# A change to a kernel

A Trainium2 kernel in Tile. Each change is traced through the code before it is run; then its result is given, and at the end why.

## The reference

~~~python
import jax, jax.numpy as jnp
from jax import lax
import numpy as np
D_MODEL = 1024
BATCH = 1
SEQ = 2048
DEPTH = 1
HEAD_A = 64
N_HEADS_A = 8
C_A = N_HEADS_A * HEAD_A
R_DECAY = 64
R_ICLR = 64
R_VRES = 32
GN_EPS = HEAD_A * 1e-5
C_B = 512
CONV_W = 3
C_C = 512
POOL_WINDOWS = (2, 4, 8, 16)
N_POOL_GROUPS = 4
G_C = C_C // N_POOL_GROUPS
N_BRANCH = 3
BRANCH_W = 512
NORM_EPS = 1e-6
N_RWKV_IN = 4 * C_A + R_DECAY + R_ICLR
N_CONV_IN = 4 * C_B
N_POOL_IN = 2 * C_C
N_GATE_IN = N_BRANCH * D_MODEL
N_IN = N_RWKV_IN + N_CONV_IN + N_POOL_IN + N_GATE_IN
kernel_name = 'hybrid_rwkv7_shortconv_pool_gated_parallel'
def rms_norm(x, g):
    xf = x.astype(jnp.float32)
    y = xf * lax.rsqrt(jnp.mean(xf * xf, axis=-1, keepdims=True) + NORM_EPS)
    return (y * g.astype(jnp.float32)).astype(x.dtype)
def token_shift(p, mu):
    p_prev = jnp.pad(p, ((0, 0), (1, 0), (0, 0)))[:, :-1]
    return p + (p_prev - p) * mu
def _rwkv7_step(state, inp):
    r_t, w_t, k_t, v_t, a_t, b_t = inp
    sa = jnp.einsum('bhvk,bhk->bhv', state, a_t)
    state = (state * w_t[:, :, None, :] + sa[..., None] * b_t[:, :, None, :]
             + v_t[..., None] * k_t[:, :, None, :])
    y_t = jnp.einsum('bhvk,bhk->bhv', state, r_t)
    return state, y_t
def rwkv7_branch(p_rwkv, w0, w_up, a0, a_up, k_k, k_a, r_k, gn_w, gn_b, v_first, vres):
    bsz, slen, _ = p_rwkv.shape
    dt = p_rwkv.dtype
    f32 = jnp.float32
    r, k, v, z, wd, ad = jnp.split(
        p_rwkv, [C_A, 2 * C_A, 3 * C_A, 4 * C_A, 4 * C_A + R_DECAY], axis=-1)
    w = -jax.nn.softplus(-(w0 + jnp.tanh(wd) @ w_up).astype(f32)) - 0.5
    v_layer = v
    if vres is not None:
        vd, v0, v_up = vres
        v = v + (v_first - v) * jax.nn.sigmoid(v0 + vd @ v_up)
    a = jax.nn.sigmoid(a0 + ad @ a_up)
    heads = lambda t: t.reshape(bsz, slen, N_HEADS_A, HEAD_A).astype(f32)
    kk = heads(k * k_k)
    kk = kk / jnp.maximum(jnp.sqrt(jnp.sum(kk * kk, axis=-1, keepdims=True)), 1e-12)
    k = k * (1 + (a - 1) * k_a)
    rh, kh, vh, ah = heads(r), heads(k), heads(v), heads(a)
    decay = heads(jnp.exp(-jnp.exp(w)))
    seq_major = lambda t: jnp.transpose(t, (1, 0, 2, 3))
    state0 = jnp.zeros((bsz, N_HEADS_A, HEAD_A, HEAD_A), f32)
    _, y = lax.scan(_rwkv7_step, state0,
                    (seq_major(rh), seq_major(decay), seq_major(kh), seq_major(vh),
                     seq_major(-kk), seq_major(kk * ah)))
    y = jnp.transpose(y, (1, 0, 2, 3))
    mean = jnp.mean(y, axis=-1, keepdims=True)
    var = jnp.mean(jnp.square(y - mean), axis=-1, keepdims=True)
    y = ((y - mean) * lax.rsqrt(var + GN_EPS)).reshape(bsz, slen, C_A)
    y = y * gn_w.astype(f32) + gn_b.astype(f32)
    bonus = jnp.sum(rh * kh * r_k.astype(f32), axis=-1, keepdims=True) * vh
    y = y + bonus.reshape(bsz, slen, C_A)
    out = y.astype(dt) * jax.nn.silu(z)
    return out, v_layer
def short_conv_branch(p_conv, conv_w):
    b, c, u, z = jnp.split(p_conv, 4, axis=-1)
    cu = c * u
    y = lax.conv_general_dilated(
        cu, conv_w[:, None, :], window_strides=(1,), padding=[(CONV_W - 1, 0)],
        dimension_numbers=('NWC', 'WIO', 'NWC'), feature_group_count=C_B)
    return b * y * jax.nn.silu(z)
def pool_branch(p_pool, pool_w, pool_scale):
    u, z = jnp.split(p_pool, 2, axis=-1)
    bsz, slen, _ = u.shape
    f32 = jnp.float32
    ug = u.reshape(bsz, slen, N_POOL_GROUPS, G_C).astype(f32)
    csum = jnp.cumsum(ug, axis=1)
    t = jnp.arange(1, slen + 1, dtype=f32)
    outs = []
    for gi, win in enumerate(POOL_WINDOWS):
        cg = csum[:, :, gi]
        prev = jnp.pad(cg, ((0, 0), (win, 0), (0, 0)))[:, :slen]
        cnt = jnp.minimum(t, float(win))[None, :, None]
        outs.append((cg - prev) / cnt - ug[:, :, gi])
    pooled = jnp.stack(outs, axis=2)
    mixed = jnp.einsum('bsgc,gcd->bsgd', pooled, pool_w.astype(f32)).reshape(bsz, slen, C_C)
    return (mixed * pool_scale.astype(f32)).astype(u.dtype) * jax.nn.silu(z)
def setup_inputs(seed: int = 0) -> dict:
    key = jax.random.key(seed)
    ks = iter(jax.random.split(key, 32))
    nrm = lambda shape, scale: scale * jax.random.normal(next(ks), shape, jnp.float32)
    uni = lambda shape, lo, hi: jax.random.uniform(next(ks), shape, jnp.float32, lo, hi)
    L = DEPTH
    Lv = DEPTH - 1
    return {
        'x': nrm((BATCH, SEQ, D_MODEL), 1.0),
        'pre_norm_w': 1.0 + nrm((L, D_MODEL), 0.1),
        'post_norm_w': 1.0 + nrm((L, D_MODEL), 0.1),
        'w_in': nrm((L, D_MODEL, N_IN), D_MODEL ** -0.5),
        'mu_shift': uni((L, N_RWKV_IN), 0.0, 1.0),
        'rwkv_w0': uni((L, C_A), -6.0, -1.0),
        'rwkv_w_up': nrm((L, R_DECAY, C_A), 0.1 * R_DECAY ** -0.5),
        'rwkv_a0': nrm((L, C_A), 0.1),
        'rwkv_a_up': nrm((L, R_ICLR, C_A), R_ICLR ** -0.5),
        'rwkv_k_k': 0.85 + nrm((L, C_A), 0.05),
        'rwkv_k_a': 1.0 + nrm((L, C_A), 0.05),
        'rwkv_r_k': nrm((L, N_HEADS_A, HEAD_A), 0.1),
        'rwkv_gn_w': 1.0 + nrm((L, C_A), 0.1),
        'rwkv_gn_b': nrm((L, C_A), 0.02),
        'vres_down': nrm((Lv, D_MODEL, R_VRES), D_MODEL ** -0.5),
        'vres_mu': uni((Lv, R_VRES), 0.0, 1.0),
        'vres_v0': nrm((Lv, C_A), 0.1),
        'vres_up': nrm((Lv, R_VRES, C_A), R_VRES ** -0.5),
        'conv_w': nrm((L, CONV_W, C_B), CONV_W ** -0.5),
        'pool_w': nrm((L, N_POOL_GROUPS, G_C, G_C), G_C ** -0.5),
        'pool_scale': 1.0 + nrm((L, C_C), 0.1),
        'w_branch': nrm((L, N_BRANCH, BRANCH_W, D_MODEL), BRANCH_W ** -0.5),
        'w_out': nrm((L, D_MODEL, D_MODEL), D_MODEL ** -0.5),
    }
def reference(x, pre_norm_w, post_norm_w, w_in, mu_shift, rwkv_w0, rwkv_w_up, rwkv_a0,
              rwkv_a_up, rwkv_k_k, rwkv_k_a, rwkv_r_k, rwkv_gn_w, rwkv_gn_b, vres_down,
              vres_mu, vres_v0, vres_up, conv_w, pool_w, pool_scale, w_branch, w_out):
    bsz, slen, _ = x.shape
    v_first = None
    for l in range(DEPTH):
        h = rms_norm(x, pre_norm_w[l])
        if l == 0:
            w_cat = w_in[l]
        else:
            w_cat = jnp.concatenate([w_in[l], vres_down[l - 1]], axis=1)
        p = h @ w_cat
        p_rwkv, p_conv, p_pool, p_gate = jnp.split(
            p[..., :N_IN],
            [N_RWKV_IN, N_RWKV_IN + N_CONV_IN, N_RWKV_IN + N_CONV_IN + N_POOL_IN], axis=-1)
        p_rwkv = token_shift(p_rwkv, mu_shift[l])
        if l == 0:
            vres = None
        else:
            vres = (token_shift(p[..., N_IN:], vres_mu[l - 1]), vres_v0[l - 1], vres_up[l - 1])
        y_a, v_layer = rwkv7_branch(p_rwkv, rwkv_w0[l], rwkv_w_up[l], rwkv_a0[l], rwkv_a_up[l],
                                    rwkv_k_k[l], rwkv_k_a[l], rwkv_r_k[l], rwkv_gn_w[l],
                                    rwkv_gn_b[l], v_first, vres)
        if l == 0:
            v_first = v_layer
        y_b = short_conv_branch(p_conv, conv_w[l])
        y_c = pool_branch(p_pool, pool_w[l], pool_scale[l])
        ys = jnp.stack([y_a, y_b, y_c], axis=0)
        proj = jnp.einsum('nbsc,ncd->nbsd', ys, w_branch[l])
        gates = jax.nn.sigmoid(p_gate.reshape(bsz, slen, N_BRANCH, D_MODEL))
        merged = jnp.einsum('bsnd,nbsd->bsd', gates, proj)
        out = merged @ w_out[l]
        x = x + rms_norm(out, post_norm_w[l])
    return x
_drawn_inputs = setup_inputs
def setup_inputs(seed=0):
    import zlib
    import numpy as np
    out = dict(_drawn_inputs(seed))
    spreads = {}
    factors = {'rwkv_w_up': 33.002, 'rwkv_a0': 4.165, 'rwkv_k_k': 8.262, 'rwkv_gn_b': 7.843}
    for name, (base, spread) in spreads.items():
        noise = np.random.default_rng([zlib.crc32(name.encode()), seed]).standard_normal(out[name].shape)
        drawn = base * np.exp(spread * noise) if base else spread * noise
        out[name] = __import__('jax').numpy.asarray(drawn.astype(out[name].dtype))
    for name, factor in factors.items():
        out[name] = (out[name] * factor).astype(out[name].dtype)
    return out
~~~

## The kernel

This version passes the check below. Parts that the changes do not touch are left out, as marked.

~~~python
import math
from contextlib import ExitStack
import concourse.bass as bass
import concourse.tile as tile
from concourse import mybir
from concourse.masks import make_identity
from concourse._compat import with_exitstack
F32 = mybir.dt.float32
F32R = mybir.dt.float32r
BF16 = mybir.dt.bfloat16
AF = mybir.ActivationFunctionType
ALU = mybir.AluOpType
AX = mybir.AxisListType
PSUM = bass.MemoryType.PSUM
P = 128
D = 1024
T = 2048
TH = 1024
BLK = 512
HK = 4
OPS = ("B11", "B21", "T2", "T1", "T3", "B22", "T4")
NB = TH // BLK
KT = D // P
C_A = 512
NCT = 4
N_RWKV = 4 * C_A + 128
OFF_CONV = N_RWKV
OFF_POOL = OFF_CONV + 4 * 512
OFF_GATE = OFF_POOL + 2 * 512
GN_EPS = 64 * 1e-5
NORM_EPS = 1e-6
WINDOWS = (2, 4, 8, 16)
DECAY = math.exp(-0.5)
V_MU = 0
V_W0 = 17
V_A0 = 21
V_KK = 25
V_KA = 29
V_RK = 33
V_GNW = 37
V_GNB = 41
V_CONV = 45
V_PS = 57
V_N = 61
@with_exitstack
def trunk_kernel(ctx, tc, x, pre_norm_w, post_norm_w, w_in, mu_shift, rwkv_w0, rwkv_w_up,
# ... lines 47 to 56 left out
    cst = ctx.enter_context(tc.tile_pool(name="cst", bufs=1))
    hp_ = ctx.enter_context(tc.tile_pool(name="hT", bufs=7))
    wp = ctx.enter_context(tc.tile_pool(name="wp", bufs=3))
    wk = ctx.enter_context(tc.tile_pool(name="wk", bufs=6))
    xp = ctx.enter_context(tc.tile_pool(name="xp", bufs=3))
    rp = ctx.enter_context(tc.tile_pool(name="rp", bufs=1))
    ps = ctx.enter_context(tc.tile_pool(name="ps", bufs=4, space=PSUM))
# ... lines 64 to 71 left out
    mD = tc.dram_tile([P, KT, T], F32, name="mD")
    hD = {o: tc.dram_tile([P, HK, BLK], F32, name=f"hD{o}") for o in OPS}
    wD = {o: tc.dram_tile([P, HK, BLK], F32, name=f"wD{o}") for o in OPS if o[0] == "T"}
    hR = {(0, 0): hD["B11"], (1, 0): hD["B21"], (1, 1): hD["B22"],
          (0, 1): tc.dram_tile([P, HK, BLK], F32, name="hDB12")}
    def mm_bank():
        return ps.tile([P, BLK], F32, tag="mm", name="mm")
    def rk_bank():
        return ps.tile([P, BLK], F32, tag="rk", name="rk")
    def work(name):
        return wk.tile([P, BLK + 16], F32, tag="wk", name=name)
    def bc(ap, axis, n):
        u = ap.unsqueeze(axis)
        shape = list(u.shape)
        shape[axis] = n
        return u.to_broadcast(shape)
    def half_of(h):
        return slice(h * 64, h * 64 + 64)
    last_x, last_lo = [None], [None]
    def load_x(j, n):
        xt = rp.tile([P, D], F32, tag=("XA", "BK", "GB", "BKs")[n % 4], name="xt")
        last_x[0] = sp.dma_start(xt, xT[j * P:(j + 1) * P, :]).ins
        return xt
    ident = cst.tile([P, P], F32, name="ident")
    make_identity(nc, ident)
    mhalf = cst.tile([P, 8], F32, name="mhalf")
    pool.memset(mhalf, -0.5)
    x0 = [load_x(0, 0), load_x(4, 1)]
    prow = rp.tile([KT, P], F32, tag="sb", name="prow")
    sp.dma_start(prow, pre_norm_w[0].rearrange("(n p) -> n p", p=P))
    x0 += [load_x(1, 2), load_x(5, 3)]
    pvec = cst.tile([P, KT], F32, name="pvec")
    vec = cst.tile([P, V_N], F32, name="vec")
    def vcol(c):
        return vec[:, c:c + 1]
    def wsplit(src):
        hi = wp.tile([P, HK, P], F32R, tag="wh", name="wh")
        act.copy(hi, src)
        lo = wp.tile([P, HK, P], F32R, tag="wl", name="wl")
        pool.tensor_tensor(lo, src, hi.bitcast(F32), ALU.subtract)
        return hi, lo
    def raw_piece(src):
        w = wp.tile([P, HK, P], F32, tag="ws", name="ws", bufs=5)
        sp.dma_start(w, src)
        return w
    def w_block(w, q, c):
        return w[q * BLK:(q + 1) * BLK, c:c + P].rearrange("(k p) n -> p k n", p=P)
    def load_w(w, c):
        return [wsplit(raw_piece(w_block(w, q, c))) for q in range(w.shape[0] // BLK)]
    def in_pair(ops, c1, c2, sink):
        return pair(ops, [w_block(w_in, q, c) for c in (c1, c2) for q in range(2)], sink)
    def product(bank, wt, op, start, stop=True):
        (hi, lo), (th, tl) = wt, op
        for k in range(HK):
            pe.matmul(bank, hi[:, k, :], th[k], start=start and k == 0, stop=False, skip_group_check=True)
            pe.matmul(bank, hi[:, k, :], tl[k], start=False, stop=False, skip_group_check=True)
            pe.matmul(bank, lo[:, k, :], th[k], start=False, stop=stop and k == HK - 1, skip_group_check=True)
    sums = [pool, pool, pool, pool]
    def pair(ops, blocks, sink):
# ... lines 131 to 139 left out
        s = wp.tile([P, HK, P], F32, tag="s", name="s", bufs=1)
# ... lines 141 to 200 left out
    def new_op(o):
        hi = hp_.tile([P, HK, BLK], F32R, tag="hh", name=f"h{o}")
        lo = hp_.tile([P, HK, BLK], F32R, tag="hl", name=f"l{o}")
        return [hi[:, k, :] for k in range(HK)], [lo[:, k, :] for k in range(HK)]
    def spare_op(o):
        hi = rp.tile([P, HK, BLK], F32R, tag="XA", name=f"h{o}")
        lo = [rp.tile([P, 2, BLK], F32R, tag=t, name=f"l{o}") for t in ("BK", "GB")]
        return [hi[:, k, :] for k in range(HK)], [lo[k // 2][:, k % 2, :] for k in range(HK)]
    def fill_op(op, k, t, eng):
        act.copy(op[0][k], t)
        eng.tensor_tensor(op[1][k], t, op[0][k].bitcast(F32), ALU.subtract)
    def normalise(xs, dg=None):
        ss = xp.tile([P, 4], F32, tag="ss", name="ss")
        for q, xt in enumerate(xs):
            act.activation(rk_bank(), xt, AF.Square, accum_out=ss[:, q:q + 1])
        rstd(ss)
        if dg is not None:
            dve.tensor_scalar(dg, ident, ss[:, 3:4], None, ALU.mult)
            return
        for xt in xs:
            dve.tensor_scalar(xt, xt, ss[:, 3:4], None, ALU.mult)
    def transposed(xt, q, o, dg=None):
        bank = rk_bank()
        for k in range(HK):
            ks = slice(k * P, (k + 1) * P)
            if dg is None:
                pe.transpose(bank[:, ks], xt[:, ks], ident)
            else:
                pe.matmul(bank[:, ks], xt[:, ks], dg, start=True, stop=True)
        dve.tensor_tensor(o.rearrange("p (k t) -> p k t", k=HK), bank.rearrange("p (k t) -> p k t", k=HK),
                          bc(pvec[:, q * HK:(q + 1) * HK], 2, P), ALU.mult)
    LO = [pool if c == "p" else dve for c in "pdpdppddddd"]
    def first_ops(x0):
        ops = {o: (hp_.tile([P, HK, BLK], F32R, tag="hh", name=f"h{o}"),
                   hp_.tile([P, HK, BLK], F32R, tag="hl", name=f"l{o}")) for o in OPS}
        xs = dict(zip((0, 4, 1, 5), x0))
        pps = rk_bank()
        pe.transpose(pps[:, :KT], prow, ident[0:KT, 0:KT])
        dve.tensor_copy(pvec, pps[:, :KT])
        tiles, diag = {}, {}
        def fetch(j):
            for b in range(2):
                jj = j + 4 * b
                xt = xs[jj] if jj in xs else load_x(jj, 2 * j + b)
                tiles[j, b] = [xt[:, q * BLK:(q + 1) * BLK] for q in range(2)]
                dg = diag[j, b] = rp.tile([P, P], F32, tag=("sa", "sc")[b], name="dg")
                normalise(tiles[j, b], dg)
        fetch(0)
        for j in range(4):
            B = {}
# ... lines 251 to 258 left out
            def put(o, t, eng):
                hi, lo = ops[o]
                t3 = t.rearrange("p (k t) -> p k t", k=HK)
                act.copy(hi[:, :, c0], t3)
                ins = eng.tensor_tensor(lo[:, :, c0], t3, hi[:, :, c0].bitcast(F32), ALU.subtract).ins
                if eng is pool:
                    last_lo[0] = ins
# ... lines 266 to 276 left out
            put("T4", t4, LO[6])
        return {o: ([h[:, k, :] for k in range(HK)], [l[:, k, :] for k in range(HK)]) for o, (h, l) in ops.items()}
    def stage_ops(half):
        for j in range(TH // P):
            t0 = half * TH + j * P
            b, c0 = divmod(j, BLK // P)
            xs = []
            for q in range(2):
                xt = work("xt")[:, :BLK]
                sp.dma_start(xt, xT[t0:t0 + P, q * BLK:(q + 1) * BLK])
                xs.append(xt)
            yield
            normalise(xs)
            yield
            for q in range(2):
                t = work("hB")[:, :BLK]
                transposed(xs[q], q, t)
                sp.dma_start(hR[q, b][:, :, c0 * P:(c0 + 1) * P], t.rearrange("p (k t) -> p k t", k=HK))
            yield
        yield from stage_sums(lambda q, b, k, cs: hR[q, b][:, k, cs], hD)
    def stage_sums(block, dst):
        for k in range(2 * HK):
            k, cs = k // 2, slice(k % 2 * 256, k % 2 * 256 + 256)
            B = {}
            for q in range(2):
                t = work("hB")
                for b in range(2):
                    B[q, b] = t[:, b * 256:(b + 1) * 256]
                    sp.dma_start(B[q, b], block(q, b, k, cs))
            yield
            for o, out_, a, b in (("T1", B[0, 0], B[0, 1], B[0, 0]), ("T3", B[0, 1], B[1, 1], B[0, 1]),
                                  ("T2", B[1, 1], B[1, 1], B[0, 0]), ("T4", B[1, 0], B[1, 0], B[1, 1])):
                dve.tensor_tensor(out_, a, b, ALU.subtract)
                sp.dma_start(dst[o][:, k, cs], out_)
            yield
    class Lazy(dict):
        def __init__(self, order, load, ahead):
            self.order, self.load, self.ahead = list(order), load, ahead
        def __getitem__(self, o):
            while self.order and (o in self.order or self.ahead):
                if o not in self.order and len(self) - self.index(o) > self.ahead:
                    break
                n = self.order.pop(0)
                self[n] = self.load(n)
            return super().__getitem__(o)
        def index(self, o):
            return list(self).index(o)
    early = {}
    def prefetch_op(o, ks):
        for k in ks:
            t = early[o, k] = work("hB")[:, :BLK]
            sp.dma_start(t, hD[o][:, k, :])
    def load_op(o):
        op = new_op(o)
        for k in range(HK):
            if (o, k) not in early:
                prefetch_op(o, [k])
            fill_op(op, k, early[o, k], dve)
        return op
    def rstd(ss):
        pool.tensor_tensor(ss[:, 2:3], ss[:, 0:1], ss[:, 1:2], ALU.add)
        pool.tensor_scalar(ss[:, 2:3], ss[:, 2:3], 1.0 / D, NORM_EPS, ALU.mult, ALU.add)
        pool.tensor_tensor(ss[:, 3:4], ss[:, 2:3], mhalf[:, 0:1], ALU.pow)
    def rwkv_cols(half, c, b, val):
        t0 = half * TH + b * BLK
        pm = work("pm")
        dve.tensor_copy(pm[:, 0:1], shc[:, c:c + 1])
        act.activation(pm[:, 1:BLK + 1], val, AF.Copy, scale=vcol(V_MU + c))
        dve.tensor_copy(shc[:, c:c + 1], pm[:, BLK:BLK + 1])
        sh = pm[:, 0:BLK]
        dve.scalar_tensor_tensor(sh, val, omu[:, c:c + 1], sh, ALU.mult, ALU.add)
        kind, i = divmod(c, NCT)
        if kind == 4:
            act.activation(sh[0:64], sh[0:64], AF.Tanh)
            return sh
        if kind == 3:
            sh = silu2(sh)
        sp.dma_start((rD, kD, vD, zD)[kind][:, i, t0:t0 + BLK], sh)
    def rwkv_pair(half, h, c):
        later = []
        def sink(e, b, val, _):
            if (e, b) == (1, 1):
                later.append(val)
                return
            rwkv_cols(half, c + e, b, val)
            if e == 1:
                rwkv_cols(half, c + 1, 1, later[0])
        yield from in_pair(h, c * P, (c + 1) * P, sink)
    def rwkv_single(half, h, c):
        up = wp.tile([P, HK, P], F32, tag="ws", name="up", bufs=5)
        for n, w in enumerate((rwkv_w_up, rwkv_a_up)):
            sp.dma_start(up[half_of(n)], w[0].rearrange("k (i n) -> k i n", i=NCT))
        uh, ul = wsplit(up)
        def sink(b, val):
            t0 = half * TH + b * BLK
            sh = rwkv_cols(half, c, b, val)
            th, tl = [wp.tile([P, HK, P], F32R, tag=t, name=t).rearrange("p k n -> p (k n)") for t in ("wh", "wl")]
            act.copy(th, sh)
            dve.tensor_tensor(tl, sh, th.bitcast(F32), ALU.subtract)
            def products():
                for n, bias in enumerate((hw0, ha0)):
                    ns = half_of(n)
                    for i in range(NCT):
                        bank = mm_bank()
                        pe.matmul(bank, uh[ns, i, :], th[ns], start=True, stop=False)
                        pe.matmul(bank, uh[ns, i, :], tl[ns], start=False, stop=False)
                        pe.matmul(bank, ul[ns, i, :], th[ns], start=False, stop=True)
                        o = work("lo")[:, :BLK]
                        act.activation(o, bank, AF.Tanh, bias=bias[:, i:i + 1], scale=0.5)
                        sp.dma_start(loraD[n][:, i, t0:t0 + BLK], o)
                    yield
            return products()
        yield from single(h, c * P, sink)
    def el(name):
        return rp.tile([P, 8, 65], F32, tag="e", name=name, bufs=10)
    def flat(t):
        return t.rearrange("p a b -> p (a b)")[:, :BLK]
    def it(t):
        return flat(t).rearrange("p (i t) -> p i t", i=NCT)
    def ct(t):
        return flat(t).rearrange("p (a t) -> p a t", t=64)
    def c4(ap):
        return ap.rearrange("p (i c) t -> p i c t", c=2)
    def group_loads(g):
        ts = [el(n) for n in ("r", "k", "v", "sw", "ta")]
        for n, d in ((1, kD), (3, loraD[0]), (4, loraD[1]), (2, vD), (0, rD)):
            sp.dma_start(it(ts[n]), d[:, :, g * P:(g + 1) * P])
        return ts
    def group_keys(ts):
        k, kk, sq = ts[1], el("kk"), el("sq")
        dve.tensor_tensor(it(kk), it(k), bc(vec[:, V_KK:V_KK + 4], 2, P), ALU.mult)
        act.activation(flat(sq), flat(kk), AF.Square)
        return ts + [kk, sq]
    def rwkv_groups(gs):
        head = group_loads(gs[0])
        yield 1
        head = group_keys(head)
        yield 2
        for g in gs:
            head = yield from rwkv_group(g, head, g + 1 if g + 1 in gs else None)
    def rwkv_group(g, head, following):
        t0 = g * P
        r, k, v, sw, ta, kk, sq = head
        bs = rk_bank()
        for i in range(NCT):
            pe.matmul(bs[:, 2 * i:2 * i + 2], it(sq)[:, i], blockones[:, 0:P:64], start=True, stop=True)
        bv = rk_bank()
        for i in range(NCT):
            pe.transpose(bv[:, i * P:(i + 1) * P], it(v)[:, i], ident)
        bvv = bv.rearrange("p (i h v) -> p h i v", i=NCT, h=2)
        dve.tensor_scalar(flat(sw), flat(sw), 1.0, None, ALU.add)
        S = el("S")
        dve.tensor_tensor_scan(flat(S), smask, flat(sw), 0.0, ALU.mult, ALU.add)
        m = rp.tile([P, 3, 8], F32, tag="gst", name="gst")
        rs = m[:, 2]
        rc = rs.rearrange("p (i c) -> p i c", c=2)
        bsv = bs[:, :8].rearrange("p (i h) -> p i h", h=2)
        for c in range(2):
            for h in range(2):
                dve.tensor_scalar(rc[half_of(h), :, c], bsv[half_of(c), :, h], 1e-24, None, ALU.max)
        dve.reciprocal(rs, rs)
        EG, EN = el("EG"), el("EN")
        pool.memset(EG[:, :, 0:1], 1.0)
        act.activation(EG[:, :, 1:65], ct(S), AF.Exp, scale=-0.5 * DECAY)
        act.activation(ct(EN), ct(S), AF.Exp, scale=0.5 * DECAY)
        for c in range(2):
            for h in range(2):
                for kind in range(2):
                    act.copy(stk[c][kind][half_of(1 - h), h], bvv[half_of(c), h])
        yield 1
        f = el("f")
        for i in range(NCT):
            dve.tensor_scalar(it(f)[:, i], it(ta)[:, i], hka[:, i:i + 1], hkb[:, i:i + 1], ALU.mult, ALU.add)
        dve.tensor_tensor(flat(f), flat(f), flat(k), ALU.mult)
        BK = rp.tile([P, 2 * NCT, P], F32, tag="BK", name="BK")
        for h in range(2):
            hs = half_of(h)
            dve.tensor_tensor(BK[hs, :, half_of(1 - h)], ct(f)[hs], ct(EN)[hs], ALU.mult)
        dve.scalar_tensor_tensor(flat(ta), flat(ta), 1.0, flat(kk), ALU.add, ALU.mult)
        for h in range(2):
            hs = half_of(h)
            dve.scalar_tensor_tensor(BK[hs, :, hs], ct(ta)[hs], 0.5, ct(EN)[hs], ALU.mult, ALU.mult)
        XA = rp.tile([P, 2, NCT, 2, P], F32, tag="XA", name="XA")
        for h in range(2):
            hs = half_of(h)
            dve.scalar_tensor_tensor(XA[hs, h, :, :, 0:64], c4(ct(kk))[hs], -1.0, c4(EG[:, :, 0:64])[hs],
                                     ALU.mult, ALU.mult)
            dve.tensor_tensor(XA[hs, h, :, :, 64:128], c4(ct(r))[hs], c4(EG[:, :, 1:65])[hs], ALU.mult)
        for i in range(NCT):
            dve.scalar_tensor_tensor(it(r)[:, i], it(r)[:, i], qrk[:, i:i + 1], it(f)[:, i], ALU.mult, ALU.mult)
        yield 3
        GB = rp.tile([P, 2, NCT, 2, 64], F32, tag="GB", name="GB")
        for c in range(2):
            for h in range(2):
                hs, os_ = half_of(h), half_of(1 - h)
                bg = rk_bank()
                for i in range(NCT):
                    pe.matmul(bg[:, i * P:(i + 1) * P], BK[hs, 2 * i + c, :],
                              XA[hs, h, i, c, :], start=True, stop=True)
                g3 = bg.rearrange("p (i t) -> p i t", i=NCT)
                g4, m3 = [t.rearrange("p (x t) -> p x t", t=64) for t in (bg, gmask)]
                dve.tensor_tensor(GB[hs, :, :, c, :], g4[hs].rearrange("p (i x) t -> p x i t", x=2), bc(m3[hs], 2, NCT),
                                  ALU.mult)
                dve.tensor_tensor(XA[os_, h, :, c, :], g3[os_], bc(gmask[os_, :], 1, NCT), ALU.mult)
            yield 1
        gn = GB[:, 0].rearrange("p i c t -> p (i c) t")
        dve.tensor_tensor(gn, gn, bc(rs, 2, 64), ALU.mult)
        quads = [(slice(q * 32, q * 32 + 32), slice(q % 2 * 32, q % 2 * 32 + 32)) for q in range(4)]
        nd = tc.dram_tile([4, 2 * NCT, 32, 32], F32, name=f"nd{g}")
        for q, (qs, bs_) in enumerate(quads):
            sp.dma_start(nd[q].rearrange("a s t -> s a t"), gn[qs, :, bs_])
        BKs = rp.tile([P, 2, 2 * NCT, 64], F32, tag="BKs", name="BKs")
        for n in range(2):
            bt = rk_bank()
            for a in range(NCT):
                pe.transpose(bt[:, a * P:a * P + P], BK[:, n * NCT + a, :], ident)
            act.copy(BKs[:, :, n * NCT:(n + 1) * NCT], bt.rearrange("p (a h k) -> p h a k", a=NCT, h=2))
            yield 1
        bb = rk_bank()
        pe.matmul(bb, blockones, flat(r), start=True, stop=True)
        dve.tensor_tensor(flat(v), bb, flat(v), ALU.mult)
        ndf = nd.rearrange("q a s t -> (q a) s t")
        NBt = rp.tile([P, 16, 16], F32, tag="BK", name="NB")
        for u in range(2):
            us = slice(u * 16, u * 16 + 16)
            for g2 in range(2):
                sp.dma_start(NBt[(2 * u + g2) * 32:(2 * u + g2) * 32 + 32], ndf[:, us, us])
        Tt = rp.tile([P, 8, 16], F32, tag="sa", name="Tt")
        tmp = rp.tile([P, 8, 16], F32, tag="sb", name="Ttmp")
        act.copy(Tt, tinit)
        for j in range(15):
            n = 15 - j
            dve.tensor_tensor(tmp[:, :, :n], bc(NBt[:, j, j + 1:], 1, 8), bc(Tt[:, :, j], 2, n), ALU.mult)
            dve.tensor_tensor(Tt[:, :, j + 1:], Tt[:, :, j + 1:], tmp[:, :, :n], ALU.add)
        tdf = td.rearrange("q a s t -> (q a) s t")
        for u in range(2):
            for g2 in range(2):
                c0 = u * 16 + g2 * 8
                sp.dma_start(tdf[:, c0:c0 + 8, u * 16:u * 16 + 16], Tt[(2 * u + g2) * 32:(2 * u + g2) * 32 + 32])
        for q, (qs, bs_) in enumerate(quads):
            sp.dma_start(TT[qs, :, bs_], td[q].rearrange("a s t -> s a t"))
        yield 8
        Td = rp.tile([P, 2 * NCT, 64], F32, tag="BK", name="Td")
        dve.transpose(Td.rearrange("p a t -> p (a t)"), TT.rearrange("p a t -> p (a t)"))
        bx = rk_bank()
        bxv = bx[:, :256].rearrange("p (a t) -> p a t", a=8)
        byv = bx[:, 256:].rearrange("p (a t) -> p a t", a=8)
        for q, (qs, bs_) in enumerate(quads):
            for a in range(2 * NCT):
                ks = slice(q * 32, q * 32 + 16)
                pe.matmul(bxv[qs, a], gn[ks, a, bs_], Td[ks, a, bs_], start=True, stop=True,
                          tile_position=(q * 32, q * 32))
        X = rp.tile([P, 2 * NCT, 32], F32, tag="sb", name="X")
        act.copy(X, bxv)
        yield 1.0
        for q, (qs, bs_) in enumerate(quads):
            for a in range(2 * NCT):
                pe.matmul(byv[qs, a], X[qs, a], TT[qs, a, bs_], start=True, stop=True, tile_position=(q * 32, q * 32))
        for q, (qs, bs_) in enumerate(quads):
            o = TT[q * 32:q * 32 + 16, :, q % 2 * 32 + 16:q % 2 * 32 + 32]
            i_ = byv[q * 32:q * 32 + 16, :, 16:32]
            if q % 2:
                act.copy(o, i_)
            else:
                dve.tensor_copy(o, i_)
        T1 = rp.tile([P, 2 * NCT, 32], F32, tag="sc", name="T1")
        for h in range(2):
            s0 = slice(h * 64, h * 64 + 32)
            dve.transpose(T1[s0].rearrange("p a t -> p (a t)"), TT[s0, :, 0:32])
        yield 1
        b1 = rk_bank()
        b1v = b1[:, :256].rearrange("p (a t) -> p a t", a=8)
        b2v = b1[:, 256:].rearrange("p (a t) -> p a t", a=8)
        M1 = rp.tile([P, 2 * NCT, 32], F32, tag="sb", name="M1")
        lowr = [(slice(h * 64, h * 64 + 32), slice(h * 64 + 32, h * 64 + 64)) for h in range(2)]
        for h, (s0, s1) in enumerate(lowr):
            for a in range(2 * NCT):
                pe.matmul(b1v[s1, a], gn[s0, a, 32:64], T1[s0, a], start=True, stop=True,
                          tile_position=(h * 64, h * 64 + 32))
            act.copy(M1[s1], b1v[s1])
        yield 1
        for h, (s0, s1) in enumerate(lowr):
            for a in range(2 * NCT):
                pe.matmul(b2v[s0, a], M1[s1, a], TT[s1, a, 32:64], start=True, stop=True,
                          tile_position=(h * 64 + 32, h * 64))
            act.copy(TT[s0, :, 32:64], b2v[s0])
        head = group_loads(following) if following else None
        by = [rk_bank()[:, :256].rearrange("p (i v) -> p i v", i=NCT) for _ in range(2)]
        ec = c4(EG)[:, :, :, 64]
        for c in range(2):
            SV, UV = stk[c]
            SN = stk[1 - c][0]
            br = rk_bank()
            r3 = br[:, :256].rearrange("p (i v) -> p i v", i=NCT)
            u3 = br[:, 256:].rearrange("p (i v) -> p i v", i=NCT)
# ... lines 572 to 574 left out
            R = rp.tile([P, NCT, 64], F32, tag="sa", name="R")
# ... lines 576 to 581 left out
            for h in range(2):
                hs = half_of(h)
                dve.tensor_tensor(UV[hs, h], u3[hs], bc(rc[hs, :, c], 2, 64), ALU.mult)
            yield 1
            bS = rk_bank()
            s3 = bS[:, :256].rearrange("p (i v) -> p i v", i=NCT)
            for i in range(NCT):
                for h in range(2):
                    pe.matmul(s3[half_of(h), i], BKs[:, h, 2 * i + c], UV[:, h, i], start=True, stop=True)
            tS = rp.tile([P, NCT, 64], F32, tag="sc", name="tS")
            for h in range(2):
                hs = half_of(h)
                dve.tensor_tensor(tS[hs], s3[hs], SV[hs, h], ALU.add)
                dve.tensor_tensor(SN[hs, h], tS[hs], bc(ec[hs, :, c], 2, 64), ALU.mult)
            yield 1
            for i in range(NCT):
                for h in range(2):
                    hs, y = half_of(h), by[h][half_of(c), i]
                    pe.matmul(y, XA[:, h, i, c, 64:128], SV[:, h, i], start=True, stop=False)
                    pe.matmul(y, GB[hs, 1, i, c], UV[hs, h, i], start=False, stop=True)
        m2 = m[:, 0].rearrange("p (i h) -> p h i", h=2)
        for h in range(2):
            dve.tensor_reduce(m2[:, h], by[h], AX.X, ALU.add)
        dve.tensor_scalar(m[:, 0], m[:, 0], -1.0 / 64, None, ALU.mult)
        d, q = el("d"), el("q")
        d4 = flat(d).rearrange("p (i h v) -> p h i v", i=NCT, h=2)
        for h in range(2):
            dve.tensor_tensor(d4[:, h], by[h], bc(m2[:, h], 2, 64), ALU.add)
        act.activation(flat(q), flat(d), AF.Square)
# ... lines 611 to 620 left out
        for i in range(NCT):
            pe.transpose(bt[:, i * P:(i + 1) * P], it(d)[:, i], ident)
        y = d
        for i in range(NCT):
# ... lines 625 to 631 left out
    def silu2(val):
        t = work("silu")[:, :BLK]
        act.activation(t, val, AF.Tanh, scale=0.5)
        dve.scalar_tensor_tensor(t, t, 1.0, val, ALU.add, ALU.mult)
        return t
    def conv_tile(half, h, i):
        def col(n):
            return OFF_CONV + n * 512 + i * P
        got, ys = {}, {}
        def conv(e, b, val, _):
            got[e, b] = val
            for b in range(NB):
                if b in ys or (0, b) not in got or (1, b) not in got or (b == 1 and 0 not in ys):
                    continue
                c, u = got[0, b], got[1, b]
                cu = work("cu")
                dve.tensor_copy(cu[:, 0:2], cvc[:, i, :])
                dve.tensor_tensor(cu[:, 2:BLK + 2], c, u, ALU.mult)
                dve.tensor_copy(cvc[:, i, :], cu[:, BLK:BLK + 2])
                act.activation(c, cu[:, 2:BLK + 2], AF.Copy, scale=qcv[:, 8 + i:9 + i])
                dve.scalar_tensor_tensor(c, cu[:, 1:BLK + 1], qcv[:, 4 + i:5 + i], c, ALU.mult, ALU.add)
                dve.scalar_tensor_tensor(c, cu[:, 0:BLK], qcv[:, i:i + 1], c, ALU.mult, ALU.add)
                ys[b] = c
        yield from in_pair(h, col(1), col(2), conv)
        done = []
        def gated(e, b, val, _):
            dve.tensor_tensor(ys[b], ys[b], silu2(val) if e else val, ALU.mult)
            done.append(b)
            if done.count(b) == 2:
                t0 = half * TH + b * BLK
                sp.dma_start(yD[1][:, i, t0:t0 + BLK], ys[b])
        yield from in_pair(h, col(0), col(3), gated)
    def pool_tile(half, h, i):
        w = WINDOWS[i]
        def sink(e, b, val, u):
            t0 = half * TH + b * BLK
            if e:
                sp.dma_start(yD[2][:, i, t0:t0 + BLK], silu2(val))
                return
            dve.tensor_copy(u[:, 0:16], plc[:, i, :])
            dve.tensor_copy(plc[:, i, :], u[:, BLK:])
            bufs = [work("win0"), work("win1")]
            step, cur, n = 1, u, 0
            while step < w:
                o = bufs[n % 2]
                x0 = 2 * step - 1
                dve.tensor_tensor(o[:, x0:], cur[:, x0:], cur[:, x0 - step:BLK + 16 - step], ALU.add)
                cur = o
                step *= 2
                n += 1
            pl = bufs[n % 2]
            o = 0
            if half == 0 and b == 0:
                cnt = xp.tile([P, 16], F32, tag="cnt", name="cnt", bufs=1)
                pool.memset(cnt, 1.0 / w)
                for t in range(w - 1):
                    pool.memset(cnt[:, t:t + 1], 1.0 / (t + 1))
                dve.tensor_tensor(pl[:, 0:16], cur[:, 16:32], cnt, ALU.mult)
                dve.tensor_tensor(pl[:, 0:16], pl[:, 0:16], u[:, 16:32], ALU.subtract)
                o = 16
            dve.scalar_tensor_tensor(pl[:, o:BLK], cur[:, 16 + o:], 1.0 / w, u[:, 16 + o:], ALU.mult, ALU.subtract)
            sp.dma_start(pD[:, i, t0:t0 + BLK], pl[:, :BLK])
        yield from in_pair(h, OFF_POOL + i * P, OFF_POOL + 512 + i * P, sink)
    def mix_pooled(half):
        for i in range(NCT):
            pw = work("pw")[:, :P]
            sp.dma_start(pw, pool_w[i])
            pwh = wp.tile([P, P], F32R, tag="pwh", name="pwh", bufs=1)
            act.copy(pwh, pw)
            pwl = wp.tile([P, P], F32R, tag="pwl", name="pwl", bufs=1)
            pool.tensor_tensor(pwl, pw, pwh.bitcast(F32), ALU.subtract)
            for b in range(NB):
                t0 = half * TH + b * BLK
                pl = work("pl")[:, :BLK]
                sp.dma_start(pl, pD[:, i, t0:t0 + BLK])
                yield
                ph = wk.tile([P, BLK + 16], F32R, tag="wk", name="ph")[:, :BLK]
                act.copy(ph, pl)
                pr = pl.bitcast(F32R)
                dve.tensor_tensor(pr, pl, ph.bitcast(F32), ALU.subtract)
                yield
                bk = mm_bank()
                pe.matmul(bk, pwh, ph, start=True, stop=False)
                pe.matmul(bk, pwh, pr, start=False, stop=False)
                pe.matmul(bk, pwl, ph, start=False, stop=True)
                z = work("z")[:, :BLK]
                sp.dma_start(z, yD[2][:, i, t0:t0 + BLK])
                dve.scalar_tensor_tensor(z, bk, qps[:, i:i + 1], z, ALU.mult, ALU.mult)
                sp.dma_start(yD[2][:, i, t0:t0 + BLK], z)
                yield
    def gate_pair(half, h, n, d):
        def sink(e, b, val, tile_):
            t = work("gate")[:, :BLK] if tile_ is None else val
            act.activation(t, val, AF.Tanh, scale=0.5)
            t0 = half * TH + b * BLK
            sp.dma_start(gD[n][d + e, :, t0:t0 + BLK], t)
        yield from in_pair(h, OFF_GATE + n * D + d * P, OFF_GATE + n * D + (d + 1) * P, sink)
    def load_y(half, n, b):
        op = spare_op("y") if half and (n, b) == (1, 1) else new_op(f"y{n}")
        for i in range(NCT):
            t0 = half * TH + b * BLK
            y = more("ya") if half else work("ya")[:, :BLK]
            sp.dma_start(y, yD[n][:, i, t0:t0 + BLK])
            fill_op(op, i, y, dve)
        return op
    def more(name):
        return flat(el(name))
    def merge_tile(half, ys, d):
        acc = [None] * NB
        for n in (1, 2, 0):
# ... lines 742 to 750 left out
            for b, bank in enumerate(banks):
                dve.scalar_tensor_tensor(gs[b], gs[b], 1.0, bank, ALU.add, ALU.mult)
                if acc[b] is None:
                    acc[b] = gs[b]
                else:
                    pool.tensor_tensor(acc[b], acc[b], gs[b], ALU.add)
        for b in range(NB):
            t0 = half * TH + b * BLK
            sp.dma_start(mD[:, d, t0:t0 + BLK], acc[b])
    def wo_block(q, b, k, cs):
        r0 = q * BLK + k * P
        return w_out[r0:r0 + P, b * BLK + cs.start:b * BLK + cs.stop]
    def load_wo(o):
        op = spare_op("w") if o == "T2" else new_op(o)
        for k in range(HK):
            t = more("wo")
            if o[0] == "T":
                sp.dma_start(t, wD[o][:, k, :])
            else:
                sp.dma_start(t, wo_block(int(o[1]) - 1, int(o[2]) - 1, k, slice(0, BLK)))
            fill_op(op, k, t, dve)
        return op
    def out_pair(ops, post, j):
        xs, vals = {}, {}
        ss = [xp.tile([P, 4], F32, tag="ss", name="so") for _ in range(2)]
# ... lines 776 to 779 left out
        def sink(e, b, val, _):
# ... lines 781 to 785 left out
            for b in range(2):
                es = slice(b * BLK, (b + 1) * BLK)
                val = vals[e, b]
                o = val if (e, b) != (1, 0) else work("o")[:, :BLK]
                dve.scalar_tensor_tensor(o, val, ss[e][:, 3:4], post[:, es], ALU.mult, ALU.mult)
                dve.tensor_tensor(xs[e, b], xs[e, b], o, ALU.add)
                sp.dma_start(outT[(j + e) * P:(j + e + 1) * P, es], xs[e, b])
        def m_block(q, e):
            return mD[:, q * HK:(q + 1) * HK, (j + e) * P:(j + e + 1) * P]
        yield from pair(ops, [m_block(q, e) for e in range(2) for q in range(2)], sink)
    class Side:
        def __init__(self, gen, rate):
            self.gen, self.rate = gen, rate
            self.credit = self.pause = 0.0
            self.done = False
        def advance(self):
            self.credit += self.rate
            while self.credit >= self.pause and not self.done:
                self.credit -= self.pause
                try:
                    n = next(self.gen)
                    self.pause = 1 if n is None else n
                except StopIteration:
                    self.done = True
        def finish(self):
            for _ in self.gen:
                pass
            self.done = True
    def run(gen, *sides):
        for _ in gen:
            for side in sides:
                side.advance()
    def first_proj(half, h, *sides):
        for c in (4, 6, 0, 2, 8, 10, 12, 14):
            if c == 0:
                run(rwkv_single(half, h, 16), *sides)
            if half == 0 and c == 4:
                with tc.issue_after(last_x[0]), tc.issue_after(last_lo[0]):
                    run(rwkv_pair(half, h, c), *sides)
            else:
                run(rwkv_pair(half, h, c), *sides)
    ops = first_ops(x0)
    vrow = rp.tile([P, P], F32, tag="sa", name="vrow")
# ... lines 829 to 835 left out
    vps = rk_bank()
    pe.transpose(vps[:, :P], vrow, ident)
    dve.tensor_copy(vec, vps[:, :V_N])
    dvec = cst.tile([P, 61], F32, name="dvec")
    used = [0]
    def derived(c, n, s1, s2):
        t = dvec[:, used[0]:used[0] + n]
        used[0] += n
        dve.tensor_scalar(t, vec[:, c:c + n], s1, s2, ALU.mult, ALU.add)
        return t
    omu = derived(V_MU, 17, -1.0, 1.0)
    hw0 = derived(V_W0, 4, 0.5, 0.0)
    ha0 = derived(V_A0, 4, 0.5, 0.0)
    hka = derived(V_KA, 4, 0.5, 0.0)
    hkb = derived(V_KA, 4, -0.5, 1.0)
    qgw = derived(V_GNW, 4, 0.25, 0.0)
    qgb = derived(V_GNB, 4, 0.25, 0.0)
    qcv = derived(V_CONV, 12, 0.25, 0.0)
    qps = derived(V_PS, 4, 0.25, 0.0)
    qrk = derived(V_RK, 4, 0.25, 0.0)
    blockones = cst.tile([P, P], F32, name="blockones")
    pool.memset(blockones, 0.0)
    pool.memset(blockones[0:64, 0:64], 1.0)
    pool.memset(blockones[64:128, 64:128], 1.0)
    gmask = cst.tile([P, P], BF16, name="gmask")
    pool.memset(gmask, 1.0)
    for h in range(2):
        for part, base in ((0, -1), (1, 0)):
            sl = gmask[h * 64:h * 64 + 64, part * 64:part * 64 + 64]
            pool.affine_select(out=sl, in_=sl, pattern=[[1, 64]], compare_op=ALU.is_ge, fill=0.0,
                               base=base, channel_multiplier=-1)
    smask = cst.tile([P, BLK], BF16, name="smask")
    pool.memset(smask, 1.0)
    pool.memset(smask.rearrange("p (c t) -> p c t", t=64)[:, :, 0:1], 0.0)
    tinit = cst.tile([P, 8, 16], BF16, name="tinit")
    pool.memset(tinit, 0.0)
    for q in range(4):
        sl = tinit[q * 32:q * 32 + 32]
        pool.affine_select(out=sl, in_=sl, pattern=[[-1, 8], [1, 16]], compare_op=ALU.not_equal,
                           fill=1.0, base=-8 * (q % 2), channel_multiplier=0)
    shc = cst.tile([P, 17], F32, name="shc")
    pool.memset(shc, 0.0)
    cvc = cst.tile([P, NCT, 2], F32, name="cvc")
    pool.memset(cvc, 0.0)
    plc = cst.tile([P, NCT, 16], F32, name="plc")
    pool.memset(plc, 0.0)
    stk = [[cst.tile([P, 2, NCT, 64], F32, name=f"stk{c}{k}") for k in range(2)] for c in range(2)]
    pool.memset(stk[0][0], 0.0)
    TT = cst.tile([P, 2 * NCT, 64], F32, name="TT")
    pool.memset(TT, 0.0)
    td = tc.dram_tile([4, 2 * NCT, 32, 32], F32, name="td")
    sp.dma_start(td.rearrange("q a s t -> (q a s t)").rearrange("(p f) -> p f", p=P), TT[:, 0:4].rearrange("p a t -> p (a t)"))
    h = ops
    first_proj(0, h)
    stage = Side(stage_ops(1), 41 / 57)
    for half in range(2):
        atoms = 168 + (60 if half == 0 else 8 * 6 - 12)
        side = Side(rwkv_groups(range(half * 8, half * 8 + 8)), 8 * 30.375 / (atoms * 1.03))
        for i in range(NCT):
            run(conv_tile(half, h, i), side)
        for i in range(NCT):
            run(pool_tile(half, h, i), side)
        mix = Side(mix_pooled(half), 25 / 84 if half else 25 / 60)
        if half:
            stage = Side(stage_sums(wo_block, wD), 16 / 60)
        for n in (1, 2, 0):
            for d in range(0, KT, 2):
                if half == 0 and n == 0 and d == KT - 2:
                    stage.finish()
                    prefetch_op("B11", range(2))
                run(gate_pair(half, h, n, d), side, stage, *([mix] if half else []))
        if half == 0:
            stage.finish()
            h = Lazy(OPS, load_op, 1)
            first_proj(1, h, side, mix)
            side.finish()
        mix.finish()
        stage.finish()
    for half in range(2):
        ys = Lazy([(n, b) for n in (1, 2, 0) for b in range(NB)], lambda o: load_y(half, *o), 2)
        for d in range(KT):
            run(merge_tile(half, ys, d), side)
        if half == 0:
            side.finish()
    wo = Lazy(OPS, load_wo, 1)
    sums[:] = [dve] * 4
    post = rp.tile([P, D], F32, tag="BKs", name="post")
# ... lines 923 to 925 left out
_INS = ["x", "pre_norm_w", "post_norm_w", "w_in", "mu_shift", "rwkv_w0", "rwkv_w_up", "rwkv_a0", "rwkv_a_up",
        "rwkv_k_k", "rwkv_k_a", "rwkv_r_k", "rwkv_gn_w", "rwkv_gn_b", "conv_w", "pool_w", "pool_scale",
        "w_branch", "w_out"]
def kernel(**inputs):
# ... lines 930 to 934 left out
    for name in _INS:
        a = _np.ascontiguousarray(inputs[name])
        arrays[f"in_{name}"] = a
        args.append(nc.dram_tensor(f"in_{name}", a.shape, mybir.dt.from_np(a.dtype), kind="ExternalInput").ap())
    args.append(nc.dram_tensor("out", (1, T, D), F32, kind="ExternalOutput").ap())
# ... lines 940 to 944 left out
~~~

## The check

Each version is built for the chip and then run in the instruction-level simulator with its race detector on. The run must end, and the outputs must be finite and agree with the reference within bounds. A version can fail by a data race, a semaphore race, a deadlock, NaN or inf, wrong values, a read of memory that it has not written, or a refusal by the build. The simulator fills memory that was never written with NaN and refuses most reads of bytes that still belong to an earlier tile. Tile gives a tile its slot at its first write; tiles of one tag take their slots in the order in which the code first writes them, while other ready work may be reordered; a deadlock over slots is found when the kernel is built.

## Change 1, to the kernel above

~~~diff
--- before.py
+++ after.py
@@ -111,7 +111,7 @@
         pool.tensor_tensor(lo, src, hi.bitcast(F32), ALU.subtract)
         return hi, lo
     def raw_piece(src):
-        w = wp.tile([P, HK, P], F32, tag="ws", name="ws", bufs=5)
+        w = wp.tile([P, HK, P], F32, tag="ws", name="ws", bufs=6)
         sp.dma_start(w, src)
         return w
     def w_block(w, q, c):
@@ -331,7 +331,7 @@
         for k in range(HK):
             if (o, k) not in early:
                 prefetch_op(o, [k])
-            fill_op(op, k, early[o, k], dve)
+            fill_op(op, k, early[o, k], pool if (OPS.index(o) * HK + k) in () else dve)
         return op
     def rstd(ss):
         pool.tensor_tensor(ss[:, 2:3], ss[:, 0:1], ss[:, 1:2], ALU.add)
@@ -363,7 +363,7 @@
                 rwkv_cols(half, c + 1, 1, later[0])
         yield from in_pair(h, c * P, (c + 1) * P, sink)
     def rwkv_single(half, h, c):
-        up = wp.tile([P, HK, P], F32, tag="ws", name="up", bufs=5)
+        up = wp.tile([P, HK, P], F32, tag="ws", name="up", bufs=6)
         for n, w in enumerate((rwkv_w_up, rwkv_a_up)):
             sp.dma_start(up[half_of(n)], w[0].rearrange("k (i n) -> k i n", i=NCT))
         uh, ul = wsplit(up)
@@ -411,7 +411,7 @@
         head = group_loads(gs[0])
         yield 1
         head = group_keys(head)
-        yield 2
+        yield 1
         for g in gs:
             head = yield from rwkv_group(g, head, g + 1 if g + 1 in gs else None)
     def rwkv_group(g, head, following):
@@ -528,7 +528,7 @@
                           tile_position=(q * 32, q * 32))
         X = rp.tile([P, 2 * NCT, 32], F32, tag="sb", name="X")
         act.copy(X, bxv)
-        yield 1.0
+        yield 1
         for q, (qs, bs_) in enumerate(quads):
             for a in range(2 * NCT):
                 pe.matmul(byv[qs, a], X[qs, a], TT[qs, a, bs_], start=True, stop=True, tile_position=(q * 32, q * 32))
@@ -853,10 +853,7 @@
     qcv = derived(V_CONV, 12, 0.25, 0.0)
     qps = derived(V_PS, 4, 0.25, 0.0)
     qrk = derived(V_RK, 4, 0.25, 0.0)
-    blockones = cst.tile([P, P], F32, name="blockones")
-    pool.memset(blockones, 0.0)
-    pool.memset(blockones[0:64, 0:64], 1.0)
-    pool.memset(blockones[64:128, 64:128], 1.0)
+    blockones = ident
     gmask = cst.tile([P, P], BF16, name="gmask")
     pool.memset(gmask, 1.0)
     for h in range(2):
@@ -875,9 +872,9 @@
                            fill=1.0, base=-8 * (q % 2), channel_multiplier=0)
     shc = cst.tile([P, 17], F32, name="shc")
     pool.memset(shc, 0.0)
-    cvc = cst.tile([P, NCT, 2], F32, name="cvc")
+    plc = cst.tile([P, NCT, 16], F32, name="plc")
+    cvc = plc[:, :, 0:2]
     pool.memset(cvc, 0.0)
-    plc = cst.tile([P, NCT, 16], F32, name="plc")
     pool.memset(plc, 0.0)
     stk = [[cst.tile([P, 2, NCT, 64], F32, name=f"stk{c}{k}") for k in range(2)] for c in range(2)]
     pool.memset(stk[0][0], 0.0)
@@ -887,10 +884,10 @@
     sp.dma_start(td.rearrange("q a s t -> (q a s t)").rearrange("(p f) -> p f", p=P), TT[:, 0:4].rearrange("p a t -> p (a t)"))
     h = ops
     first_proj(0, h)
-    stage = Side(stage_ops(1), 41 / 57)
+    stage = Side(stage_ops(1), 41 / 55)
     for half in range(2):
         atoms = 168 + (60 if half == 0 else 8 * 6 - 12)
-        side = Side(rwkv_groups(range(half * 8, half * 8 + 8)), 8 * 30.375 / (atoms * 1.03))
+        side = Side(rwkv_groups(range(half * 8, half * 8 + 8)), 8 * 30.25 / (atoms * 1.0))
         for i in range(NCT):
             run(conv_tile(half, h, i), side)
         for i in range(NCT):
~~~

### Trace

1. The hunks in order.
 - `raw_piece`: tag "ws" of pool `wp`, `bufs` 5 to 6.
 - `load_op`: the engine of `fill_op` becomes `pool if (...) in () else dve`.
 - `rwkv_single`: the tile `up`, same tag "ws", `bufs` 5 to 6.
 - `rwkv_groups`: the second yield 2 to 1.
 - `rwkv_group`: `yield 1.0` to `yield 1`.
 - `blockones`: the [P, P] F32 tile and its three memsets go; the name is bound to `ident`.
 - `cvc`: the [P, NCT, 2] tile goes; `cvc = plc[:, :, 0:2]`, with `plc` allocated before it.
 - `stage` rate 41/57 to 41/55; `side` rate 8 * 30.375 / (atoms * 1.03) to 8 * 30.25 / atoms.

2. The "ws" tag. A tile is [128, 4, 128] F32, 4 * 128 * 4 = 2048 bytes per partition. One slot more costs 2048 bytes. The `blockones` tile that goes was 128 * 4 = 512 bytes, and `cvc` was 4 * 2 * 4 = 32 bytes, perhaps padded to 128 bytes. The net growth is about 1.4 to 1.5 KiB per partition. Does it fit the roughly 208 KiB of the Trainium skill's SBUF page? Printed pools: `hT` 7 * 2 tags * 4 * 512 * 4 = 7 * 2 * 8192 = 114688. `wk` 6 * 528 * 4 = 12672. `rp`: "e" 10 * 8 * 65 * 4 = 20800; XA 2 * 4 * 2 * 128 * 4 = 8192; BK 4096; GB 4096; BKs 4096; "sa", "sc" and "sb" 1024 each; "gst" 96, perhaps padded to 128. That is about 44480.

3. Continuing the sum. `wp`: "wh" 3 * 2048, "wl" 3 * 2048, "ws" 6 * 2048, "s" 2048, "pwh" and "pwl" 512 each: 12288 + 12288 + 2048 + 1024 = 27648. `xp`: "ss" 3 * 16, perhaps padded to 128 each, 384 or less, and "cnt" 64, perhaps padded to 128. `cst`: ident 512, mhalf 32, pvec 32, vec 244, dvec 244, gmask 256, smask 1024, tinit 256, shc 68, plc 256, four stk 2048 each = 8192, TT 2048; with padding about 13.5 KiB, say 13600. Total: 114688 + 12672 + 44480 + 27648 + 512 + 13600 = 213600. The limit of about 208 KiB is about 212,800. The printed sum sits about 800 bytes over a limit given only as approximate, so it has to be redone carefully.

4. Exact bytes. cst unpadded: 512 + 32 + 32 + 244 + 244 + 256 + 1024 + 256 + 68 + 256 + 8192 + 2048 = 13164. rp: 20800 + 8192 + 12288 + 3072 + 96 = 44448. xp: 48 + 64 = 112. Total unpadded: 114688 + 12672 + 44448 + 27648 + 112 + 13164 = 212732. The passing version, with 2048 less and 544 more, is 211228. Against about 212,800 the new total leaves about 100 bytes unpadded. With 32-byte rounding per slot: vec and dvec 256 each, shc 96, giving +12 +12 +28 = 52; "ss" 3 * 32 gives +48; the total is 212832, about at the limit. So it fits at 32-byte rounding and not at 128. "Approximately 208 KiB" and unprinted tiles (left-out lines 47 to 56 and 64 to 71, and the partly left out `first_ops`) decide it. The exchange of one 2048-byte slot for the two constant tiles looks fitted to this limit; space stays open as a lesser risk.

5. `load_op`. `OPS.index(o) * HK + k` runs 0 to 27. Membership in the empty tuple is False for each, so the engine is `dve` throughout. `o` comes from OPS, so `index` never raises. No instruction changes.

6. The yields and rates. `Side.advance` adds `rate`, subtracts `pause`, and steps the generator; `1` and `1.0` act alike. In half 0, atoms = 228: old rate 243 / 234.84 = 1.0347, new 242 / 228 = 1.0614. The code moves slightly earlier in emission. Can a group read DRAM that is not emitted yet? Group g of half 0 loads `kD`, `vD`, `rD`, `loraD` at `g * P`, all written in `first_proj(0, h)`, which completes before `side` exists. For half 1 `first_proj(1, ...)` runs with the old half-0 `side`, whose groups are 0 to 7, and `side.finish()` follows; the new side starts after. That closes ordering for the groups.

7. The `stage` rate: 41/55 = 0.745 in place of 0.719. `stage_ops(1)` yields 3 times for each of 8 j and 2 for each of 8 sums, 40 yields. It writes `hR` and `hD`, which hold nothing that half 0 reads: `h = ops` is on chip. `stage.finish()` stands before `prefetch_op("B11", range(2))`. Faster emission cannot skip that line.

8. The aliased `cvc`. Who uses bytes `plc[:, :, 0:2]`? `conv_tile` reads `cvc[:, i, :]` into `cu[:, 0:2]` and then writes it from `cu[:, BLK:BLK + 2]`. `pool_tile` reads `plc[:, i, :]` into `u[:, 0:16]` and writes `u[:, BLK:]` to it. In half 0 conv tiles 0 to 3 run first; after b = 1, `cvc[:, i]` holds c*u at times 1022 and 1023. No zeroing lies between them and `pool_tile(0, h, 0)`, since both memsets stand once at setup.

9. Does `pool_tile` at half 0, b = 0 read those columns? `u[:, 0:2]` gets them as the history at times -16 and -15. For w = 16 step 1: `x0 = 1`, o[1:] = cur[1:] + cur[0:]. Step 2: from 3. Step 4: from 7. Step 8: x0 = 15, o[15:]. Output column 16 + t sums u[t + 1 .. t + 16]. For t = 0 this takes u[1] .. u[16], so u[1] enters with w = 16 at t = 0 only. u[0] never enters. So one token of group 3 is wrong at half 0, time 0, with count 1: the factor 1 / (t + 1) = 1 leaves the full c*u at time 1023 as an error in the pooled value.

10. The reverse direction: half 1's `conv_tile` b = 0 reads `cvc[:, i]` after `pool_tile(0, h, i)` stored u at times 1008 and 1009 there. The convolution at times 1024 and 1025 then takes the pool's history in place of c*u at 1022 and 1023, for all 512 channels. Finite, but wrong at two tokens.

11. `blockones = ident`. Uses: `bs` takes `blockones[:, 0:P:64]` as the moving operand, columns 0 and 64. Formerly column 0 held ones in rows 0 to 63 and column 64 ones in rows 64 to 127, so the product of `it(sq)[:, i]` summed kk squared over a head. With identity columns the result is kk squared of channel 0 and of channel 64 only. `rs` becomes 1 over that single square instead of over the sum of 64.

12. That `rs` scales `gn` (`bc(rs, 2, 64)`) and `UV` through `rc`, hence the whole delta-rule recurrence. The single square can be tiny, so the factor is many times too large (about 64 typically, more when the channel is near zero). The removal-strength then exceeds 1 and the state update is no longer contractive: eigenvalue 1 - a|kk|²/kk0² gives factors such as -30 per token, and over 2048 tokens the state can grow past fp32's 3.4e38. 30^t passes it near t = 26 for repeated directions; random directions in 64 dimensions slow this but growth per token in norm squared is about 1 + 30²/64, some 15, so overflow follows within about 70 tokens. Does the clamp 1e-24 bound it? No, it only bars division by zero.

13. The bonus `pe.matmul(bb, blockones, flat(r))` also becomes a copy of each channel's own product, finite and wrong. All operands are legal: `ident` is F32 [128, 128], written by `make_identity` before.

14. Weighing. Races and missing waits find no ground: Tile tracks the aliased tile, and every byte of `plc` is written by the memset. Space is a slim remaining risk. The certain fault is in the numbers: head norms replaced by one channel's square make the recurrence diverge from the first 128-token group on. Once the state overflows, inf minus inf gives NaN in `y` and the group norm, and the output is not finite, which is met ahead of a comparison. The forecast is NaN or inf, with wrong values as the alternative if growth stays bounded.

Verdict before the run: it produces NaN or inf (chance of passing: 2 in 100).

### Result

The version produced NaN or inf.

~~~text
NonfiniteError: Ttmp_2359 has 4 nonfinite elements, 0.390625%
~~~

## Trying a fix

Step 11 holds the fault. `Ttmp` is `tmp`: 4 nonfinite elements at 0.390625% means 1024 elements, 128 * 8 * 1, so `n` is 1 and `j` is 14; a product with entries of the `rs`-scaled `gn` overflows inside the solve. Steps 8 to 10 add the `cvc` alias. Both tiles must return without outgrowing SBUF.

~~~diff
--- before.py
+++ after.py
@@ -427,5 +427,7 @@
         dve.tensor_scalar(flat(sw), flat(sw), 1.0, None, ALU.add)
         S = el("S")
-        dve.tensor_tensor_scan(flat(S), smask, flat(sw), 0.0, ALU.mult, ALU.add)
+        for a in range(2 * NCT):
+            cs = slice(a * 64, a * 64 + 64)
+            dve.tensor_tensor_scan(flat(S)[:, cs], smask, flat(sw)[:, cs], 0.0, ALU.mult, ALU.add)
         m = rp.tile([P, 3, 8], F32, tag="gst", name="gst")
         rs = m[:, 2]
@@ -854,5 +856,8 @@
     qps = derived(V_PS, 4, 0.25, 0.0)
     qrk = derived(V_RK, 4, 0.25, 0.0)
-    blockones = ident
+    blockones = cst.tile([P, P], F32, name="blockones")
+    pool.memset(blockones, 0.0)
+    pool.memset(blockones[0:64, 0:64], 1.0)
+    pool.memset(blockones[64:128, 64:128], 1.0)
     gmask = cst.tile([P, P], BF16, name="gmask")
     pool.memset(gmask, 1.0)
@@ -862,7 +867,6 @@
             pool.affine_select(out=sl, in_=sl, pattern=[[1, 64]], compare_op=ALU.is_ge, fill=0.0,
                                base=base, channel_multiplier=-1)
-    smask = cst.tile([P, BLK], BF16, name="smask")
+    smask = cst.tile([P, 64], BF16, name="smask")
     pool.memset(smask, 1.0)
-    pool.memset(smask.rearrange("p (c t) -> p c t", t=64)[:, :, 0:1], 0.0)
     tinit = cst.tile([P, 8, 16], BF16, name="tinit")
     pool.memset(tinit, 0.0)
@@ -874,5 +878,5 @@
     pool.memset(shc, 0.0)
     plc = cst.tile([P, NCT, 16], F32, name="plc")
-    cvc = plc[:, :, 0:2]
+    cvc = cst.tile([P, NCT, 2], F32, name="cvc")
     pool.memset(cvc, 0.0)
     pool.memset(plc, 0.0)
~~~

Block ones give head sums again, and `cvc` keeps its own history. The two tiles cost 544 bytes; cutting `smask` from 1024 to 128 bytes frees 896, so the total falls below the one that built with six "ws" slots. Eight scans of 64 columns, each starting from 0.0, equal the masked scan of 512. What remains is a left-out use of `smask`, or an ordering fault from the new rates that the overflow hid. Chance of passing: 88 in 100.

The patched version passed the check.

The patched version passed, so the block ones, the separate `cvc` and the eight scans agree with the reference in the simulator; it was not run on a chip. The patch cures the fault. It gives up the space saved by the two constant tiles and issues seven more scan instructions in each group. It keeps six "ws" slots and the new rates. No run tested the `cvc` hunk or the smaller `smask` alone, and whether that cut was needed for space is untested.

## Why change 1 failed

The rule comes from the arithmetic of the code: the triangular substitution multiplies entries of `gn` that are scaled by `rs`, and dividing by the squared norm of the head's key keeps those entries from growing with the ratio of that norm to one channel. Before the change, columns 0 and 64 of `blockones` each summed the squares of one head's 64 channels. A second rule concerns carried history: `cvc` and `plc` both live from one half to the next, so they need separate bytes. A chip would be harmed too: the arithmetic is ordinary fp32 and no checker rule is involved (not run).

The trace in hindsight. The forecast was right. Step 11 decided it: "kk squared of channel 0 and of channel 64 only".

Steps 12 and 14 put the first overflow in the wrong place (whether early or late in tokens is open, since the group is not named). "overflow follows within about 70 tokens" in the state and "inf minus inf gives NaN in `y`" are false of the first failure: it is in the last trip of a chain over 16 tokens, ahead of that group's state update and `y`. The factor of about 15 in norm squared was a guess.

The space doubt of step 4 is settled for the failing version: the build took six "ws" slots. Its sum, 212732, recounts, as do the rates in step 6. The patched version holds 352 bytes less by the same count. Steps 8 to 10 found a real second fault, which no run tested alone; they leave out the matching group 3 error at time 1024.

To carry over. When a constant matrix is replaced by another of the same shape, work out what each product with its columns computes, and follow a lost normaliser first into any repeated multiplication, such as a triangular substitution, before later state.
